# A change to a kernel

A Trainium2 kernel in raw Bass. Each change is traced through the code before it is run; then its result is given, and at the end why.

## The inputs

From the reference program:

~~~python
D_MODEL = 1024
BATCH = 1
SEQ = 1024
DEPTH = 1
RET_HEADS = 4
RET_DK = 128
RET_DV = 256
RET_CHUNK = 128
RET_QK = RET_HEADS * RET_DK
RET_V = RET_HEADS * RET_DV
ROPE_BASE = 10000.0
CONV_WIDTH = 1024
CONV_K = 3
IN_SPLITS = (RET_QK, RET_QK, RET_V, RET_V, CONV_WIDTH, CONV_WIDTH, CONV_WIDTH, D_MODEL, D_MODEL)
IN_WIDTH = 2 * RET_QK + 2 * RET_V + 3 * CONV_WIDTH + 2 * D_MODEL
PEER_HEADS = 8
PEER_NKEYS = 128
PEER_NEXPERTS = PEER_NKEYS * PEER_NKEYS
PEER_QDIM = 256
PEER_HALF = PEER_QDIM // 2
PEER_TOPK = 16
PEER_TOK_BLOCK = 128
PLE_DIM = 256
EPS = 1e-6
kernel_name = "hybrid_retention_shortconv_peer_block"
_drawn_inputs = setup_inputs
def setup_inputs(seed: int = 0) -> dict:
    key = jax.random.key(seed)
    ks = jax.random.split(key, 24)
    f32 = jnp.float32
    nrm = lambda k, shape, scale: jax.random.normal(k, shape, f32) * scale
    return {
        "x": nrm(ks[0], (BATCH, SEQ, D_MODEL), 1.0),
        "p": nrm(ks[1], (DEPTH, BATCH, SEQ, PLE_DIM), 1.0),
        "g_mix": 1.0 + nrm(ks[2], (DEPTH, D_MODEL), 0.01),
        "w_in": nrm(ks[3], (DEPTH, D_MODEL, IN_WIDTH), D_MODEL ** -0.5),
        "conv_w": nrm(ks[4], (DEPTH, CONV_K, CONV_WIDTH), CONV_K ** -0.5),
        "conv_b": nrm(ks[5], (DEPTH, CONV_WIDTH), 0.01),
        "w_ret_up": nrm(ks[6], (DEPTH, RET_V, D_MODEL), RET_V ** -0.5),
        "w_conv_up": nrm(ks[7], (DEPTH, CONV_WIDTH, D_MODEL), CONV_WIDTH ** -0.5),
        "w_out": nrm(ks[8], (DEPTH, D_MODEL, D_MODEL), D_MODEL ** -0.5),
        "g_ffn": 1.0 + nrm(ks[9], (DEPTH, D_MODEL), 0.01),
        "w_peer_q": nrm(ks[10], (DEPTH, D_MODEL, PEER_HEADS * PEER_QDIM), D_MODEL ** -0.5),
        "peer_k1": nrm(ks[11], (DEPTH, PEER_HEADS, PEER_NKEYS, PEER_HALF), PEER_HALF ** -0.5),
        "peer_k2": nrm(ks[12], (DEPTH, PEER_HEADS, PEER_NKEYS, PEER_HALF), PEER_HALF ** -0.5),
        "peer_u": nrm(ks[13], (DEPTH, PEER_NEXPERTS, D_MODEL), D_MODEL ** -0.5),
        "peer_v": nrm(ks[14], (DEPTH, PEER_NEXPERTS, D_MODEL), 0.5),
        "g_ple": 1.0 + nrm(ks[15], (DEPTH, D_MODEL), 0.01),
        "w_ple_proj": nrm(ks[16], (DEPTH, PLE_DIM, D_MODEL), PLE_DIM ** -0.5),
        "w_ple_gate": nrm(ks[17], (DEPTH, D_MODEL, D_MODEL), D_MODEL ** -0.5),
        "g_final": 1.0 + nrm(ks[18], (D_MODEL,), 0.01),
    }
def setup_inputs(seed=0):
    import zlib
    import numpy as np
    out = dict(_drawn_inputs(seed))
    spreads = {}
    factors = {'conv_b': 3.753, 'g_ffn': 2.716, 'g_ple': 8.0, 'g_final': 5.812}
    for name, (base, spread) in spreads.items():
        noise = np.random.default_rng([zlib.crc32(name.encode()), seed]).standard_normal(out[name].shape)
        drawn = base * np.exp(spread * noise) if base else spread * noise
        out[name] = __import__('jax').numpy.asarray(drawn.astype(out[name].dtype))
    for name, factor in factors.items():
        out[name] = (out[name] * factor).astype(out[name].dtype)
    return out
~~~

## The kernel

This version passes the check below. Parts that the changes do not touch are left out, as marked.

~~~python
import collections
from contextlib import ExitStack
import numpy as np
import concourse.bass as bass
from concourse import mybir
F32 = mybir.dt.float32
F32R = mybir.dt.float32r
BF16 = mybir.dt.bfloat16
U32 = mybir.dt.uint32
ALU = mybir.AluOpType
ACT = mybir.ActivationFunctionType
AX_X = mybir.AxisListType.X
P = 128
D = 1024
T = 1024
DC = D // P
HALF = 512
HEADS, DK, DV = 4, 128, 256
CHUNK = 128
NCH = T // CHUNK
PH, NKEYS, TOPK = 8, 128, 16
# ... lines 22 to 25 left out
NE = NKEYS
R_PAIR = 0
M1_PAIR = R_PAIR + 3 * HEADS
C_PAIR = M1_PAIR + DC
M2_PAIR = C_PAIR + 3 * DC // 2
O_PAIR = M2_PAIR + DC
Q_PAIR = O_PAIR + DC // 2
S1 = Q_PAIR + PH
A_PAIR = 2 * S1
B_PAIR = A_PAIR + NE // 2
P_PAIR = B_PAIR + NE // 2
F_PAIR = P_PAIR + 1
PAIRS = F_PAIR + DC // 2 - S1
# ... lines 39 to 42 left out
NS = 3
TS = NS * P
TDN = T - TS
ND = TT - NS
# ... lines 47 to 49 left out
EG = 4
NGRP = NE // EG
LEAD = 16
SPAN = 18
UDOTS = NS * P
DOTS = 2 * UDOTS
WIDTH = (TS, TDN)
START = (0, TS)
CHUNKS = (TS // CHUNK, TDN // CHUNK)
# ... lines 59 to 65 stand in the diff
ACC = (0, 1, 0)
# ... lines 67 to 73 stand in the diff
RING_B = (3, 4, 5, 7, 8, 9, 10, 11, 12)
def tile_of(m):
    return LEAD + SPAN * (m // 16) + m % 16 + 1
def row_homes():
    homes, before, turn, last, used = [], [], [], {}, collections.Counter()
    for k in range(DOTS):
        ring = RING if k < due(SHIFT_ROWS) else RING_END if k < A_DOTS else RING_B
        home = min(ring, key=lambda r: last.get(r, -1))
        homes.append(home)
# ... lines 83 to 94 left out
        self.uses, self.filled0, self.before = uses, filled, before
# ... lines 96 to 108 left out
SCRATCH_S1 = (SCRATCH_R[0], SCRATCH_R[1] + 2 * PH)
# ... lines 110 to 136 left out
def build(nc, x_t, p_t, stream, u_rows, v_rows, key_t, gains, conv_c, rope, head_c, shape_c, out_t,
          score_d, act_d, gate_d, res_d):
    with ExitStack() as ctx:
# ... lines 140 to 143 left out
        base = (nc.sbuf_base + 31) // 32 * 32
# ... lines 145 to 153 left out
        set1 = base
# ... lines 155 to 168 left out
        s_idx = lay("s_idx", [P, NS, P], U32)
        lay = region(ring0)
        raw = lay("raw", [P, 2, D], F32)
        w_hi = lay("w_hi", [P, 2, D], F32R)
        w_lo = lay("w_lo", [P, 2, D], F32R)
# ... lines 174 to 176 left out
        for ps in range(2):
# ... lines 178 to 204 left out
        for ps in range(2):
# ... lines 206 to 225 left out
        s_top = lay("s_top", [P, NS, PH, TOPK], F32)
        lay = region(set2 + 48 * 1024)
        atok = [lay(f"atok{t}", [P, D], F32) for t in range(2)]
        s_ix = lay("s_ix", [P, NS, PH, 3 * TOPK], U32)
        lay = region(set2 + 61 * 1024)
        s_gate = lay("s_gate", [P, NS, P], F32)
        s_dot = lay("s_dot", [P, NS, P], F32)
        lay = region(set2 + 30 * 1024)
        keys0 = lay("keys0", [P, 2 * PH, NKEYS], F32)
# ... lines 235 to 241 left out
        sc = lay("sc", [P, NS, 2 * PH, NKEYS], F32)
        lay = region(set1 + 40 * 1024)
        s_eq = lay("s_eq", [P, PH * TOPK, TOPK], BF16)
        s_pos = [lay(f"s_pos{i}", [P, PH, TOPK], U32) for i in range(2)]
        s_picked = lay("s_picked", [P, 3, P], F32)
        s_gsum = lay("s_gsum", [P, PH], F32)
        lay = region(set1)
        scores = lay("scores", [P, PH * 2, NKEYS], F32)
# ... lines 250 to 253 left out
        keys1 = lay("keys1", [P, 2 * PH, NKEYS], F32)
        qrow, keys = [hot[:, 0:2, 0:TS], qrow1], [keys0, keys1]
        lay = region(tmp0)
        eq = lay("eq", [P, PH * TOPK, TOPK], BF16)
# ... lines 258 to 261 left out
        sel_ix = lay("sel_ix", [P, PH, 3 * TOPK], U32)
        sel_v = lay("sel_v", [P, PH, TOPK], F32)
        pos = [lay(f"pos{i}", [P, PH, TOPK], U32) for i in range(2)]
        picked = lay("picked", [P, 3, P], F32)
        gsum = lay("gsum", [P, PH], F32)
# ... lines 267 to 303 left out
        raw_in = [sem("raw_in0"), sem("raw_in1")]
        hi_made = sem("hi_made")
        tile_split = sem("tile_split")
        tile_done = sem("tile_done")
# ... lines 308 to 347 left out
        tops_ready = sem("tops_ready")
        exp_done = sem("exp_done")
# ... lines 350 to 386 left out
        def _(sp):
            def load(pair, s):
                sp.dma_start(raw[:, s, :], stream[bass.ds(2 * pair + s, 1)].rearrange("a p n -> p (a n)")) \
                    .then_inc(raw_in[s], 16)
# ... lines 391 to 407 left out
            with sp.Fori(1, S1) as pair:
                for s in range(2):
                    sp.wait_ge(tile_split, 2 * pair + s - 1)
                    load(pair, s)
            with sp.Fori(0, S1) as i:
                for s in range(2):
                    sp.wait_ge(tile_split, 2 * S1 + 2 * i + s - 1)
                    load(i, s)
            with sp.Fori(S1, B_PAIR - S1) as row:
                for s in range(2):
                    sp.wait_ge(tile_split, 2 * S1 + 2 * row + s - 1)
                    load(row, s)
            for s in range(2):
                sp.wait_ge(tile_split, 2 * B_PAIR + s - 1)
                load(B_PAIR - S1, s)
            with sp.Fori(1, NE // 2 + 1) as i:
                for s in range(2):
                    sp.wait_ge(v_split, 2 * i + s - 1)
                    load(B_PAIR - S1 + i, s)
            with sp.Fori(0, DC // 2) as i:
                for s in range(2):
                    sp.wait_ge(tile_split, F_TILE + 2 * i + s - 1)
                    load(F_PAIR - S1 + i, s)
# ... lines 431 to 433 left out
            sp.wait_ge(out_st, 16 * DC)
        @block.gpsimd
        def _(pool):
            def split(pair, s, tile, peeled):
                pool.wait_ge(raw_in[s], 16 * pair + 16)
                if not peeled:
                    pool.wait_ge(tile_done, tile - 1)
                pool.sem_inc(passed_pool, 1)
                pool.tensor_copy(w_hi[:, s, :], raw[:, s, :]).then_inc(hi_made, 1)
# ... lines 443 to 448 stand in the diff
                    pool.tensor_tensor(dst_lo[:, c, :], src[:, c % 4, :], dst_hi[:, c, :].bitcast(F32),
                                       ALU.subtract).then_inc(norm_lo[1], 1)
            at_row = [0]
            def gather():
                k = at_row[0]
                at_row[0] += 1
                t, n = divmod(k % UDOTS, P)
                if k == 0:
                    pool.wait_ge(idx_ready, NS)
                    pool.wait_ge(atok_in, 2)
                if k == A_DOTS:
                    pool.wait_ge(tile_done, 2 * B_PAIR)
                    for q in act_st:
                        pool.wait_ge(q, 16 + 16 * (NE // 2))
# ... lines 463 to 468 left out
            split(0, 0, 0, True)
            split(0, 1, 1, True)
            odd_rows(0, 0, a_lo[0], a_hi[0], rowb[0])
            with pool.Fori(1, Q_PAIR + 1) as pair:
                for s in range(2):
                    split(pair, s, 2 * pair + s, False)
            odd_rows(1, 3 * DC, mix_lo[0], mix_hi[0], rowb[0])
            with pool.Fori(Q_PAIR + 1, Q_PAIR + NORM_TURN + 1) as pair:
                for s in range(2):
                    split(pair, s, 2 * pair + s, False)
            odd_rows(2, 4 * DC, a_lo[1], a_hi[1], rowb[1])
            with pool.Fori(Q_PAIR + NORM_TURN + 1, S1) as pair:
# ... lines 481 to 487 stand in the diff
                    gather()
            pool.wait_ge(tile_done, 2 * B_PAIR)
            for n in range(NE):
                pool.wait_ge(v_hi_made, n + 1)
                pool.tensor_tensor(v_lo[n // EG % 2][:, n % EG, :], raw[:, n % 2, :],
                                   v_hi[n // EG % 2][:, n % EG, :].bitcast(F32), ALU.subtract).then_inc(v_split, 1)
                if n >= EG:
                    for _ in range(3 if n % EG == EG - 1 else 2):
# ... lines 496 to 499 left out
            pool.wait_ge(h_ready, NE)
            pool.wait_ge(dot_done, DOTS)
            for s in range(2):
                split(P_PAIR, s, P_TILE + s, False)
            for s in range(2):
                split(F_PAIR, s, F_TILE + s, False)
            odd_rows(4, 8 * DC + 2, b_lo, b_hi, rowb[2])
            with pool.Fori(1, DC // 2) as i:
                for s in range(2):
                    split(F_PAIR + i, s, F_TILE + 2 * i + s, False)
        @block.tensor
        def _(pe):
            def tile_mm(tile, use, s, rhs_hi, rhs_lo, ready=None, norm=None, amid=None, parts=FULL):
                pe.wait_ge(tile_split, tile + 1)
                pe.wait_ge(main_drained[s], use + 1)
                for c in range(DC):
# ... lines 516 to 521 left out
                    for wt, rows in ((w_hi, rhs_hi), (w_hi, rhs_lo), (w_lo, rhs_hi)):
                        for dst, src, n in parts:
                            last = pe.matmul(main[s][:, dst:dst + n],
                                             wt[:, s, c * P:(c + 1) * P],
                                             rows[:, c, src:src + n],
                                             start=(c == 0 and wt is w_hi and rows is rhs_hi),
                                             stop=(c == DC - 1 and wt is w_lo))
                last.then_inc(tile_done, 1)
# ... lines 530 to 564 left out
            def head(h, ps, first=False):
                m = retention_scratch(h, ps)
                tile, use, heads = 2 * S1 * ps + 6 * h, S1 * ps + 3 * h, HEADS * ps + h
                at, hi, lo = PARTS[ps], a_hi[ps], a_lo[ps]
                tile_mm(tile, use, 0, hi, lo, norm=2 * ps if first else None, parts=at)
                if not first:
# ... lines 571 to 574 left out
                if not first:
                    out_part(m, h, ps, 1)
                tile_mm(tile + 2, use + 1, 0, hi, lo, parts=at)
                if not first:
# ... lines 579 to 589 left out
                if not first:
# ... lines 591 to 604 left out
            def key_scores(h, s, ps):
                m = query_scratch(h, ps)
                pe.wait_ge(main_drained[s], S1 * ps + Q_PAIR + h + 2)
# ... lines 608 to 612 left out
            def queries(h, ps, first=False):
                pair = S1 * ps + Q_PAIR + h
                tile_mm(2 * pair, pair, 0, mix_hi[ps], mix_lo[ps], norm=1 + 2 * ps if first else None, parts=PARTS[ps])
                if not first:
                    key_scores(h - 1, 1, ps)
                tile_mm(2 * pair + 1, pair, 1, mix_hi[ps], mix_lo[ps], parts=PARTS[ps])
                key_scores(h, 0, ps)
            def mixers(ps):
                base, at = S1 * ps, PARTS[ps]
                head(0, ps, True)
                if ps == 0:
                    with pe.Fori(1, HEADS) as h:
# ... lines 625 to 637 left out
                def of_a(pair, s, **more):
                    tile_mm(2 * pair + s, pair, s, a_hi[ps], a_lo[ps], parts=at, **more)
                def of_mix(pair, s, **more):
                    tile_mm(2 * pair + s, pair, s, mix_hi[ps], mix_lo[ps], parts=at, **more)
                of_a(base + M1_PAIR, 0, amid=variance)
                of_mix(base + M1_PAIR, 1, ready=2 * DC * ps)
                with pe.Fori(1, DC) as n:
                    of_a(base + M1_PAIR + n, 0)
                    of_mix(base + M1_PAIR + n, 1)
                with pe.Fori(0, DC // 2) as i:
                    for k in range(6):
                        of_a(base + C_PAIR + 3 * i + k // 2, k % 2)
                of_a(base + M2_PAIR, 0)
                pe.wait_ge(z_used, DC * ps + DC + 1)
                of_mix(base + M2_PAIR, 1)
                with pe.Fori(1, DC) as n:
                    of_a(base + M2_PAIR + n, 0)
                    of_mix(base + M2_PAIR + n, 1)
                with pe.Fori(0, DC // 2) as i:
                    for s in range(2):
                        of_a(base + O_PAIR + i, s, ready=2 * DC * ps + DC if s == 0 else None)
# ... lines 659 to 666 left out
            pe.wait_ge(main_drained[0], Q_PAIR + 1)
# ... lines 668 to 673 left out
            pe.wait_ge(atok_saved, NS)
# ... lines 675 to 678 left out
            with pe.Fori(STAT_TURN + 1, PH) as h:
                queries(h, 0)
            key_scores(PH - 1, 1, 0)
# ... lines 682 to 688 left out
            with pe.Fori(1, PH) as h:
                queries(h, 1)
            key_scores(PH - 1, 1, 1)
            def quarter(m, first=None):
                for w in range(2):
                    pe.wait_ge(oh_act, 2 * m + w + 1)
                    pe.wait_ge(gates_drained, 2 * m + w + 1)
                    if w == 0 and first is not None:
                        pe.wait_ge(sel_drained, first + 1)
# ... lines 698 to 707 left out
            def expert_tile(pair, s):
                tile_mm(2 * pair + s, pair, s, mix_hi[1], mix_lo[1], parts=DENSE)
            pe.wait_ge(scr_drained[1], query_scratch(PH - 1, 1).drained("s1"))
            with pe.Fori(0, LEAD // 2) as i:
                for s in range(2):
                    expert_tile(A_PAIR + i, s)
            with pe.Fori(0, ND) as j:
                for k in range(SPAN):
                    expert_tile(A_PAIR + LEAD // 2 + SPAN // 2 * j + k // 2, k % 2)
                    if k == 0:
                        select(j)
                    elif k <= 16:
                        quarter(16 * j + k - 1, first=j if k == 1 else None)
            with pe.Fori(0, (NE - LEAD - SPAN * ND) // 2) as i:
                for s in range(2):
                    expert_tile(A_PAIR + (LEAD + SPAN * ND) // 2 + i, s)
# ... lines 724 to 741 left out
            with pe.Fori(0, TURN_AT // 2) as i:
# ... lines 743 to 756 left out
            with pe.Fori((TURN_AT + 2) // 2, NGRP // 2 - 1) as i:
# ... lines 758 to 763 left out
            def ple_part(n):
                s = n % 2
                if n % 4 == 0:
                    pe.wait_ge(tile_split, P_TILE + n // 4 + 1)
                    pe.wait_ge(row_lo, 4 * DC + 2)
                pe.wait_ge(main_drained[s], P_MAIN + n // 2 + 1)
                for c in range(2):
                    col = (n % 4 * 2 + c) * P
                    for wt, pt in ((w_hi, p_hi), (w_hi, p_lo), (w_lo, p_hi)):
                        for half in range(2):
                            last = pe.matmul(main[s][:, half * HALF:(half + 1) * HALF],
                                             wt[:, n // 4, col:col + P], pt[:, c, half * HALF:(half + 1) * HALF],
                                             start=(c == 0 and wt is w_hi and pt is p_hi),
                                             stop=(c == 1 and wt is w_lo))
                last.then_inc(tile_done if n % 4 == 3 else ple_filled, 1)
            ple_part(0)
            ple_part(1)
            pe.wait_ge(s_added, NS)
# ... lines 782 to 784 left out
            with pe.Fori(0, DC // 2) as i:
# ... lines 786 to 789 left out
        def _(act):
# ... lines 791 to 794 left out
                act.activation(sqb[ps][:, c % 2, :], src, ACT.Square).then_inc(sq_done, 1)
            def rough_rstd(ps, slot, done, count):
                act.activation(nt0[ps][:, :], slot[:, 0:(TS, TDN, T)[ps]], ACT.Ln, bias=eps_t[:, 0:1]).then_inc(done, 1)
                act.wait_ge(done, count + 1)
                act.activation(nt0[ps][:, :], nt0[ps][:, :], ACT.Exp, scale=-0.5).then_inc(done, 1)
            def norm_std(norm, ps, slot):
                act.wait_ge(stat_filled, norm + 1)
                rough_rstd(ps, scr[slot], std_done, 2 * norm)
            def hi_rows(dst, norm, ps):
# ... lines 804 to 809 stand in the diff
            act.sem_inc(gate_st[1], 16)
            act.sem_inc(score_st[0], 16)
            act.sem_inc(score_st[1], 16)
            def load_head(hc):
                act.dma_start(headc[:, :], hc[:, 0:2 * CHUNK]).then_inc(headc_in, 16)
                act.dma_start(headz[:, :], hc[:, 2 * CHUNK:2 * CHUNK + 2]).then_inc(headc_in, 16)
            act.wait_ge(ones_set, 3)
            for c in range(DC):
                act.wait_ge(x_in[0][c], 16)
# ... lines 819 to 822 left out
            def ret_hi(cs, ps):
                for c in cs:
                    act.wait_ge(ret_ready, 8 * ps + 2 * (c // 2) + 3)
                    act.copy(mix_hi[ps][:, c, :], res_row(c, ps)).then_inc(row_hi, 1)
            def head(h, ps, first=False, last=False):
                m = retention_scratch(h, ps)
                tile, heads, w = 2 * S1 * ps + 6 * h, HEADS * ps + h, WIDTH[ps]
                if not first:
                    for e in range(2):
                        act.wait_ge(scr_filled, m.filled(f"o{e}"))
                        act.wait_ge(ret_ready, 2 * heads - 1)
                        act.copy(y[ps][:, e, :], scr[e][:, 0:w]).then_inc(scr_drained[e], 1)
                if last:
                    ret_hi(range(0, 3), ps)
                if not last:
                    if not first:
                        act.wait_ge(states_ready, heads)
                        load_head(head_c[bass.ds(h, 1)].rearrange("a p n -> p (a n)"))
                    act.wait_ge(tile_done, tile + 3)
                    act.copy(alike(vrow[ps][:, :], ps), cols(main[0], ps)).then_inc(main_drained[0], 1)
                if not first:
# ... lines 844 to 853 left out
                if not first:
                    act.wait_ge(scr_filled, m.filled("var"))
                    rough_rstd(ps, scr[1], gstd_done, 2 * (heads - 1))
                if not last:
                    act.wait_ge(scr_filled, m.filled("v0"))
                    act.copy(vtok[ps][:, :, 0:P], scr[0][:, 0:w].rearrange("p (n k) -> p n k", n=CHUNKS[ps])) \
                        .then_inc(scr_drained[0], 1)
                    act.wait_ge(tile_done, tile + 4)
                    act.copy(alike(vrow[ps][:, :], ps), cols(main[1], ps)).then_inc(main_drained[1], 1)
                    act.wait_ge(tile_done, tile + 5)
                    if not first:
# ... lines 865 to 867 left out
                    act.copy(vtok[ps][:, :, P:DV], scr[1][:, 0:w].rearrange("p (n k) -> p n k", n=CHUNKS[ps])) \
                        .then_inc(scr_drained[1], 1)
                    act.wait_ge(tile_done, tile + 6)
                    act.activation(alike(g[ps][:, 1, :], ps), cols(main[1], ps), ACT.Sigmoid).then_inc(sig_ready, 1)
            def mixers(ps, after_heads):
                base = S1 * ps
                head(0, ps, first=True)
                if ps == 0:
                    with act.Fori(1, HEADS) as h:
                        head(h, ps)
                else:
                    for h in range(1, HEADS):
                        head(h, ps)
                head(HEADS, ps, last=True)
                ret_hi(range(4, DC), ps)
                after_heads()
                def gate(tile, merged):
                    act.wait_ge(tile_done, tile + 1)
                    act.wait_ge(merged_done, merged)
                    act.activation(alike(sg[ps][:, :], ps), cols(main[0], ps), ACT.Sigmoid) \
                        .then_inc(main_drained[0], 1)
# ... lines 889 to 904 stand in the diff
                for c in range(DC):
                    act.wait_ge(row_lo, 2 * DC * ps + DC + c + 1)
                    act.dma_start(res_row(c, ps), x_t[c * P:(c + 1) * P, START[ps]:START[ps] + WIDTH[ps]]) \
                        .then_inc(x_in[ps][c], 16)
# ... lines 909 to 914 stand in the diff
                norm_std(norm, ps, 1)
                act.dma_start(keys[ps][:, :, :], key_t).then_inc(keys_in, 16)
                hi_rows(mix_hi[ps], norm, ps)
# ... lines 918 to 923 stand in the diff
                act.dma_start(kept[:, cs, :], res[:, cs, 0:TS]).then_inc(res_st[cs.start // 2], 16)
            act.wait_ge(row_turned, DC)
            for t, slot in ((2, main[0]), (0, scr[0]), (1, scr[1])):
                act.copy(atok[t][:, :], slot[:, :]).then_inc(atok_saved, 1)
            act.wait_ge(res_st[0], 16)
            def scores_in(h, s):
                m = query_scratch(h, 0)
                act.wait_ge(scr_filled, m.filled(f"s{s}"))
                act.copy(sc[:, :, 2 * h + s, :], scr[1][:, 0:TS].rearrange("p (t n) -> p t n", t=NS)) \
# ... lines 933 to 940 left out
            for h in range(1, PH):
# ... lines 942 to 952 left out
                    norm_std(2, 1, 0)
                if h > STAT_TURN + 1:
                    for c in range(4 * (h - STAT_TURN - 2), min(DC, 4 * (h - STAT_TURN - 1))):
                        act.wait_ge(row_made, 2 * DC + c + 1)
                        act.copy(a_hi[1][:, c, :], rowb[1][:, c % 4, :]).then_inc(row_hi, 1)
            scores_in(PH - 1, 1)
            def tokens_up():
                m = retention_scratch(HEADS, 1)
                act.wait_ge(scr_drained[0], m.drained("mean"))
                act.wait_ge(scr_drained[1], m.drained("var"))
                act.copy(scr[1][:, :], atok[0][:, :]).then_inc(atok_in, 1)
                act.copy(scr[0][:, :], atok[1][:, :]).then_inc(atok_in, 1)
                for t in range(NS):
                    act.wait_ge(tops_ready, t + 1)
                    act.activation(s_top[:, t, :, :], s_top[:, t, :, :], ACT.Exp).then_inc(exp_done, 1)
            mixers(1, tokens_up)
            def scores_out(h, s):
                m = query_scratch(h, 1)
                act.wait_ge(scr_filled, m.filled(f"s{s}"))
                act.wait_ge(score_st[s], 16 * h + 16)
                act.copy(stage[:, s, :], scr[1][:, 0:TDN]).then_inc(scr_drained[1], 1)
                act.wait_ge(scr_drained[1], m.drained(f"s{s}"))
                act.dma_start(score_d[:, :, bass.ds(2 * h + s, 1), :].rearrange("t p a n -> p t (a n)"),
                              stage[:, s, :].rearrange("p (t n) -> p t n", t=ND)).then_inc(score_st[s], 16)
            query(0, 0, 1)
            query(0, 1, 1)
            scores_out(0, 0)
            with act.Fori(1, PH) as h:
# ... lines 981 to 984 left out
            scores_out(PH - 1, 1)
            def softmax(n, values):
                act.wait_ge(tops_ready, n + 1)
                act.activation(values[:, :, :], values[:, :, :], ACT.Exp).then_inc(exp_done, 1)
            def load_scores(j):
                act.dma_start(scores[:, :, :], score_d[j].rearrange("p h n -> p h n")).then_inc(score_in, 16)
            for s in range(2):
                act.wait_ge(score_st[s], 16 * PH + 16)
            load_scores(0)
            def gelu(e):
                s = e % 2
                act.wait_ge(tile_done, 2 * A_PAIR + e + 1)
# ... lines 997 to 1000 left out
                act.wait_ge(main_drained[s], A_PAIR + e // 2 + 2)
                act.dma_start(act_d[e], actb[:, s, :]).then_inc(act_st[s], 16)
            def weigh_hots(m):
                j, q = divmod(m, 16)
# ... lines 1005 to 1011 left out
            def gates_out(m):
# ... lines 1013 to 1016 left out
                for w in range(2):
                    at = 8 * (m % 4) + 4 * w
                    act.wait_ge(gates_filled, 2 * m + w + 3)
                    act.copy(buf[:, :, at:at + 4].rearrange("p e t -> p t e"),
# ... lines 1021 to 1036 left out
            def v_cast(n):
                b, k = divmod(n, EG)
                act.wait_ge(raw_in[n % 2], 16 * (B_PAIR + n // 2) + 16)
                act.copy(v_hi[b % 2][:, k, :], raw[:, n % 2, :]).then_inc(v_hi_made, 1)
            def h_cast(b, k):
                act.wait_ge(h32_ready, EG * b + k + 1)
                act.copy(h_hi[b % 2][:, k, :], h32[b % 2][:, k, :]).then_inc(hhi_ready, 1)
            swap_at = min(m for m in range(16 * ND) if due(2 * S1 + tile_of(m) - 1) > 2 * P)
            for e in range(NE):
# ... lines 1046 to 1051 stand in the diff
                    load_scores(1)
                if 0 <= j < ND:
                    if 1 <= k <= 16:
                        gates_out(16 * j + k - 1)
                    if k < 16:
                        weigh_hots(16 * j + k)
                        if 16 * j + k == swap_at:
                            act.wait_ge(dot_done, 2 * P)
                            act.copy(scr[0][:, :], atok[2][:, :]).then_inc(atok_in, 1)
                            sparse_gelu(1)
                    if k == SPAN - 1 and j + 1 < ND:
                        softmax(NS + j + 1, sel_v)
# ... lines 1064 to 1067 left out
                if e == NE - 5:
# ... lines 1069 to 1071 left out
                if e == NE - 4:
# ... lines 1073 to 1075 left out
                if e == NE - 2:
# ... lines 1077 to 1079 left out
            act.wait_ge(tile_done, 2 * B_PAIR)
# ... lines 1081 to 1089 left out
            for b in range(NGRP - 1):
                act.wait_ge(b_filled, DC * b + 8)
                if b == 5:
                    act.wait_ge(dot_done, UDOTS + P)
                    act.copy(out0[:, :], scr[0][:, :]).then_inc(s_out, 1)
                if b == TURN_AT - 1:
                    act.wait_ge(dot_done, UDOTS + 2 * P)
                    act.copy(rows[13][:, :], scr[1][:, :]).then_inc(s_out, 1)
# ... lines 1098 to 1106 left out
            act.copy(rows[9][:, :], scr[0][:, :]).then_inc(s_out, 1)
# ... lines 1108 to 1110 left out
            for c in range(2):
                act.wait_ge(p_in[c], 16)
                act.copy(p_hi[:, c, :], p_raw[:, c, :]).then_inc(row_hi, 1)
            def ple_out(n):
                s = n % 2
                if n % 4 == 3:
                    act.wait_ge(tile_done, P_TILE + n // 4 + 1)
                else:
                    act.wait_ge(ple_filled, n - n // 4 + 1)
                act.copy(ple[:, n, :], main[s][:, :]).then_inc(main_drained[s], 1)
            act.wait_ge(s_added, NS)
# ... lines 1122 to 1129 left out
            for c in range(DC):
                act.wait_ge(row_made, 4 * DC + c + 1)
                act.copy(b_hi[:, c, :], rowb[2][:, c % 4, :]).then_inc(row_hi, 1)
                if c % 2:
                    ple_out(4 + c // 2)
            with act.Fori(0, DC // 2) as i:
                for s in range(2):
                    act.wait_ge(tile_done, F_TILE + 2 * i + s + 1)
# ... lines 1138 to 1145 left out
        def _(dve):
# ... lines 1147 to 1167 left out
            def norm_rows(norm, ps, first, which, dst_lo, dst_hi, spare=lambda: None):
# ... lines 1169 to 1177 left out
                for c in range(0, DC, 2):
                    if c + 2 < DC:
                        row(c + 2)
                    dve.wait_ge(row_hi, first + c + 1)
                    dve.tensor_tensor(dst_lo[:, c, :], rowb[ps][:, c % 4, :], dst_hi[:, c, :].bitcast(F32),
                                      ALU.subtract).then_inc(norm_lo[0], 1)
# ... lines 1184 to 1235 left out
            def rank_sparse(n):
                h, t = divmod(n, NS)
                dve.wait_ge(sc_in, 2 * h + 2)
                return rank((sc[:, t, 2 * h, :], sc[:, t, 2 * h + 1, :]), s_v16, s_left, s_cand, s_candl,
                            lambda a, at: s_ix[:, t, h, a * TOPK + at:a * TOPK + at + 8],
                            lambda at: s_top[:, t, h, at:at + 8])
            def sparse_parts():
                for n in range(NS * PH):
# ... lines 1244 to 1246 left out
            def rank_some(n):
                for _ in range(n):
                    next(parts, None)
            def pick_begin(values, sums):
                settled()
                steps.then(dve.tensor_copy(sums[:, :], values[:, :, 0:1].rearrange("p h a -> p (h a)")))
                steps.then(dve.tensor_tensor(values, values, sums[:, :].unsqueeze(2).to_broadcast([P, PH, TOPK]),
                                             ALU.subtract))
                dve.sem_inc(tops_ready, 1)
            def pick_places(ix, at):
                settled()
                places = ix[:, :, 2 * TOPK:3 * TOPK]
                steps.mark(dve.tensor_scalar(at[0][:, :, :], places, 4, None, ALU.logical_shift_right))
                steps.mark(dve.tensor_scalar(at[1][:, :, :], places, TOPK - 1, None, ALU.bitwise_and))
            def pick_key(ix, at, same, dst, which, between=lambda: None):
                same4 = same[:, :, :].rearrange("p (h k) a -> p h k a", h=PH)
                settled()
                steps.mark(dve.tensor_tensor(
                    same[:, :, :],
                    at[which][:, :, :].rearrange("p h k -> p (h k)").unsqueeze(2).to_broadcast([P, PH * TOPK, TOPK]),
                    iota[:, 0:TOPK].unsqueeze(1).to_broadcast([P, PH * TOPK, TOPK]), ALU.is_equal))
                between()
                settled()
                steps.mark(dve.tensor_tensor(
                    same4, same4,
                    ix[:, :, which * TOPK:(which + 1) * TOPK].unsqueeze(2).to_broadcast([P, PH, TOPK, TOPK]), ALU.mult))
                between()
                settled()
                steps.mark(dve.tensor_reduce(dst[:, which, :], same[:, :, :], AX_X, ALU.add))
            def pick_end(n, values, sums, dst):
                dve.wait_ge(exp_done, n + 1)
                settled()
                steps.then(dve.tensor_reduce(sums[:, :], values, AX_X, ALU.add))
# ... lines 1280 to 1290 stand in the diff
                pick_end(t, s_top[:, t, :, :], s_gsum, s_gate[:, t, :])
                settled()
                dve.sem_inc(idx_ready, 1)
            at_dot = [0]
            def dot(left_to_do=1):
                for _ in range(left_to_do):
                    k = at_dot[0]
                    at_dot[0] += 1
                    if k >= DOTS:
                        return
                    t, n = divmod(k % UDOTS, P)
# ... lines 1302 to 1340 left out
            def lo_of(ps, first, dst_lo, dst_hi, cs=range(DC)):
                for c in cs:
                    dve.wait_ge(row_hi, 4 * DC * ps + first + c + 1)
                    dve.tensor_tensor(dst_lo[:, c, :], res_row(c, ps), dst_hi[:, c, :].bitcast(F32), ALU.subtract) \
                        .then_inc(row_lo, 1)
            def head(h, ps, first=False, last=False):
                m = retention_scratch(h, ps)
                heads, n_ch, w = HEADS * ps + h, CHUNKS[ps], WIDTH[ps]
                tile, use = 2 * S1 * ps + 6 * h, S1 * ps + 3 * h
                if not last:
                    for s, dst in ((0, kT[ps]), (1, qT[ps])):
                        dve.wait_ge(tile_done, tile + s + 1)
                        if s and not first:
                            dve.wait_ge(scr_filled, m.filled("o1"))
                        if not (first and s == 0):
# ... lines 1356 to 1360 left out
                        if ps and s == 0:
                            rank_some(4)
                if not first:
# ... lines 1364 to 1367 left out
                    for e in range(2):
                        dve.tensor_tensor(y[ps][:, e, :], y[ps][:, e, :], scr[0][:, 0:w], ALU.subtract) \
# ... lines 1370 to 1384 left out
                if not first:
# ... lines 1386 to 1388 left out
                    if last:
                        lo_of(ps, DC, mix_lo[ps], mix_hi[ps], range(1, 4))
                    newton(ps, scr[1], gstd_done, 2 * heads, scr_drained[1], m.drained("var"))
                    for e in range(2):
                        steps.mark(dve.tensor_tensor(y[ps][:, e, :], y[ps][:, e, :], nt0[ps][:, :], ALU.mult))
                    settled()
                    for e in range(2):
                        dve.tensor_tensor(res_row(2 * (h - 1) + e, ps), y[ps][:, e, :], g[ps][:, e, :], ALU.mult) \
                            .then_inc(ret_ready, 1)
# ... lines 1398 to 1404 stand in the diff
                    dve.wait_ge(scr_filled, m.filled("kv"))
                    for n in range(3 + ps):
                        kv = scr[0][:, n * DV:(n + 1) * DV]
                        held = row_of(carry, h)
                        dst = held if ps == 0 and n == 2 else state[ps][:, n, :]
                        if n == 0 and ps == 0:
                            ins = dve.tensor_copy(dst, kv)
                        else:
                            ins = dve.scalar_tensor_tensor(dst, state[ps][:, n - 1, :] if n else held, headz[:, 1:2],
# ... lines 1414 to 1420 left out
                    if ps:
                        rank_some(3)
            def mixers(ps, spare):
                base = S1 * ps
                dve.wait_ge(rope_in[ps], 32)
                head(0, ps, first=True)
                if ps == 0:
                    with dve.Fori(1, HEADS) as h:
# ... lines 1429 to 1437 left out
                def gated(n):
                    pair = base + M1_PAIR + n
                    dve.wait_ge(main_drained[0], pair + 2)
                    dve.wait_ge(tile_done, 2 * pair + 2)
                    dve.tensor_tensor(alike(res_row(n, ps), ps), cols(main[1], ps), alike(sg[ps][:, :], ps),
                                      ALU.mult).then_inc(main_drained[1], 1)
                    dve.wait_ge(main_drained[1], pair + 2)
                    dve.sem_inc(merged_done, 1)
                    spare(2 * (M1_PAIR + n) + 1)
                def conv(i):
                    for k in range(2):
                        tiles = [3 * k, 3 * k + 1, 3 * k + 2]
                        s_ch, s_cb = tiles[1] % 2, tiles[2] % 2
                        pairs = [base + C_PAIR + 3 * i + t // 2 for t in tiles]
# ... lines 1452 to 1459 left out
                        dve.wait_ge(tile_done, 2 * pair_ch + s_ch + 1)
# ... lines 1461 to 1473 left out
                        dve.wait_ge(tile_done, 2 * pair_cb + s_cb + 1)
# ... lines 1475 to 1479 left out
                        dve.tensor_tensor(row_of(mix_lo[ps], j), zs[:, :], row_of(mix_hi[ps], j).bitcast(F32),
                                          ALU.subtract).then_inc(z_used, 1)
                        spare(2 * C_PAIR + 6 * i + 3 * k + 2)
                def merge(n):
                    pair = base + M2_PAIR + n
                    r = res_row(n, ps)
                    dve.wait_ge(main_drained[0], pair + 2)
                    dve.wait_ge(tile_done, 2 * pair + 2)
                    dve.tensor_tensor(alike(sg[ps][:, :], ps), cols(main[1], ps), alike(sg[ps][:, :], ps), ALU.mult) \
                        .then_inc(main_drained[1], 1)
                    dve.wait_ge(main_drained[1], pair + 2)
                    steps.then(dve.tensor_tensor(r, r, sg[ps][:, :], ALU.add))
                    dve.sem_inc(merged_done, 1)
                    if not isinstance(n, int) or n < DC - 1:
                        spare(2 * (M2_PAIR + n) + 1)
                def add_out(i):
                    norm = 1 + 2 * ps
                    for s in range(2):
                        r = res_row(2 * i + s, ps)
                        at = DC * norm + 2 * i + s
                        dve.wait_ge(tile_done, 2 * (base + O_PAIR + i) + s + 1)
# ... lines 1501 to 1505 left out
                        if not isinstance(i, int) or 2 * i + s < DC - 1:
                            spare(2 * (O_PAIR + i) + s)
                if ps == 0:
                    with dve.Fori(0, DC) as n:
                        gated(n)
                    dve.memset(pbuf[0][:, 0:2], 0.0).then_inc(ones_set, 1)
                    dve.wait_ge(ones_set, 4)
                    with dve.Fori(0, DC // 2) as i:
                        inside = steps.enter(i, 2 * 4)
                        conv(i)
                        steps.leave(inside, DC // 2)
                    with dve.Fori(0, DC - 1) as n:
                        inside = steps.enter(n, 1)
# ... lines 1519 to 1531 stand in the diff
                        merge(n)
                dve.wait_ge(tile_done, 2 * (base + M2_PAIR + DC - 1) + 1)
                lo_of(ps, 2 * DC, a_lo[ps], a_hi[ps], range(DC - 1))
                merge(DC - 1)
                lo_of(ps, 2 * DC, a_lo[ps], a_hi[ps], range(DC - 1, DC))
                steps.then(dve.memset(nt2[ps][:, :], 0.0))
                for c in range(DC):
                    dve.wait_ge(x_in[ps][c], 32)
                if ps == 0:
                    with dve.Fori(0, DC // 2) as i:
# ... lines 1542 to 1549 left out
            for c in range(DC):
                add_square(2, c, 1)
                if c % 4 == 3:
                    rank_some(8)
            norm_rstd(2, 1, 0)
            norm_rows(2, 1, 4 * DC, 0, a_lo[1], a_hi[1], lambda: rank_some(3))
            rank_some(44)
            mixers(1, lambda tile: dot_until(due(tile)))
            for tile in range(2 * Q_PAIR, 2 * S1):
                dve.wait_ge(tile_done, 2 * S1 + tile)
                dot_until(due(tile - 1))
            def hots(m, w):
                j, q = divmod(m, 16)
# ... lines 1563 to 1579 left out
            def pick(n):
                ix, values = sel_ix[:, :, :], sel_v[:, :, :]
                pick_begin(values, gsum)
                pick_places(ix, pos)
                pick_key(ix, pos, eq, picked, 0)
                pick_key(ix, pos, eq, picked, 1)
# ... lines 1586 to 1588 left out
            dve.wait_ge(tile_done, 2 * A_PAIR)
# ... lines 1590 to 1592 left out
            for j in range(ND + 1):
                if j < ND:
                    dve.wait_ge(score_in, 16 * j + 16)
                for h in range(PH):
                    if j:
# ... lines 1598 to 1602 left out
                        dot_until(due(2 * S1 + tile_of(m) - 1))
                    elif h:
                        dot_until(due(2 * S1 + 2 * h - 2))
# ... lines 1606 to 1608 left out
                    if j:
                        for w in range(2):
                            hots(m + 1, w)
                        dot_until(due(2 * S1 + tile_of(m + 1) - 1))
                if j == 3:
                    weigh_sparse(1)
                if j < ND:
                    pick(NS + j)
# ... lines 1617 to 1626 left out
            def lo_of_group(b, k):
                u = b % 2
                dve.wait_ge(hhi_ready, EG * b + k + 1)
                dve.tensor_tensor(h_lo[u][:, k, :], h32[u][:, k, :], h_hi[u][:, k, :].bitcast(F32), ALU.subtract) \
# ... lines 1631 to 1658 left out
            for c in range(2):
                dve.wait_ge(row_hi, 8 * DC + c + 1)
                dve.tensor_tensor(p_lo[:, c, :], p_raw[:, c, :], p_hi[:, c, :].bitcast(F32), ALU.subtract) \
# ... lines 1662 to 1670 left out
            with dve.Fori(0, DC // 2) as i:
# ... lines 1672 to 1709 left out
def kernel(x, p, g_mix, w_in, conv_w, conv_b, w_ret_up, w_conv_up, w_out, g_ffn, w_peer_q, peer_k1,
# ... lines 1711 to 1728 left out
    u_tiles = a(peer_u)[0].reshape(NE, P, DC, P).transpose(0, 3, 2, 1).reshape(NE, P, D)
    ple_tiles = weight_tiles(a(w_ple_proj)[0]).reshape(2, 4, P, PLE).transpose(0, 2, 1, 3).reshape(2, P, D)
    stream = np.concatenate([
        np.stack(parts), w_o, weight_tiles(a(w_peer_q)[0]), u_tiles, a(peer_v)[0].reshape(NE, P, D),
# ... lines 1733 to 1736 left out
    arrays = {
# ... lines 1738 to 1742 left out
        "key_t": keys.transpose(3, 0, 1, 2).reshape(P, 2 * PH, NKEYS),
# ... lines 1744 to 1751 left out
    score_d = nc.dram_tensor("score_d", (ND, P, 2 * PH, NKEYS), F32, kind="Internal").ap()
    act_d = nc.dram_tensor("act_d", (NE, P, TDN), F32, kind="Internal").ap()
# ... lines 1754 to 1758 left out
~~~

## The check

Each version is built for the chip and then run in the instruction-level simulator with its race detector on. The run must end, and the outputs must be finite and agree with the reference within bounds. A version can fail by a data race, a semaphore race, a deadlock, NaN or inf, wrong values, a read of memory that it has not written, or a refusal by the build. The simulator fills memory that was never written with NaN and refuses most reads of bytes that still belong to an earlier tile.

## Change 1, to the kernel above

~~~diff
--- before.py
+++ after.py
@@ -59,7 +59,8 @@
 FULL = ((0, 0, HALF), (HALF, HALF, HALF))
 PARTS = (((0, 0, TS),), ((0, 0, HD), (HALF, HD, HD)))
 DENSE = PARTS[1]
-PICKED_AT = 30
+PICKED_AT = 41
+ACT_CASTS = 2 * (S1 + M1_PAIR) + 2
 STAT_TURN = 2
 TURN_AT = 22
 NORM_TURN = 5
@@ -67,7 +68,8 @@
 LAST_ROWS = 2 * S1 + NE - 8
 SHIFT_ROWS = 2 * S1 + NE - 24
 def due(tile):
-    return max(0, 5 * (min(tile, LAST_ROWS) - PICKED_AT) // 2)
+    early = max(0, 3 * (min(tile, 2 * S1) - PICKED_AT))
+    return early + max(0, 5 * (min(tile, LAST_ROWS) - 2 * S1) // 2)
 A_DOTS = due(LAST_ROWS)
 RING = tuple(range(8))
 RING_END = (3, 4, 5, 6, 7)
@@ -443,6 +445,10 @@
                 pool.wait_ge(hi_made, tile + 1)
                 pool.tensor_tensor(w_lo[:, s, :], raw[:, s, :], w_hi[:, s, :].bitcast(F32), ALU.subtract) \
                     .then_inc(tile_split, 1)
+            def low_half(s, tile):
+                pool.wait_ge(hi_made, tile + 1)
+                pool.tensor_tensor(w_lo[:, s, :], raw[:, s, :], w_hi[:, s, :].bitcast(F32), ALU.subtract) \
+                    .then_inc(tile_split, 1)
             def odd_rows(norm, first, dst_lo, dst_hi, src):
                 for c in range(1, DC, 2):
                     pool.wait_ge(row_hi, first + c + 1)
@@ -481,7 +487,10 @@
                 for s in range(2):
                     split(pair, s, 2 * pair + s, False)
             for tile in range(2 * S1, 2 * B_PAIR):
-                split(tile // 2, tile % 2, tile, False)
+                if tile < ACT_CASTS:
+                    split(tile // 2, tile % 2, tile, False)
+                else:
+                    low_half(tile % 2, tile)
                 if tile == 2 * (S1 + Q_PAIR) + 1:
                     odd_rows(3, 7 * DC, mix_lo[1], mix_hi[1], rowb[1])
                 while at_row[0] < due(tile - 2 * S1):
@@ -804,6 +813,12 @@
                 for c in range(DC):
                     act.wait_ge(row_made, norm * DC + c + 1)
                     act.copy(dst[:, c, :], rowb[ps][:, c % 4, :]).then_inc(row_hi, 1)
+            def high_half(tile, pair, s):
+                act.wait_ge(raw_in[s], 16 * pair + 16)
+                act.wait_ge(tile_done, tile - 1)
+                act.copy(w_hi[:, s, :], raw[:, s, :]).then_inc(hi_made, 1)
+            def after(pair, s):
+                high_half(2 * pair + s + 2, pair + 1, s)
             act.sem_inc(act_st[0], 16)
             act.sem_inc(act_st[1], 16)
             act.sem_inc(gate_st[0], 16)
@@ -889,16 +904,25 @@
                 done = 3 * DC * ps
                 with act.Fori(0, DC) as n:
                     gate(2 * (base + M1_PAIR + n), done + n + 1)
+                    if ps:
+                        for s in range(2):
+                            after(base + M1_PAIR + n, s)
                 with act.Fori(0, DC // 2) as i:
                     for k in range(2):
                         pair = base + C_PAIR + 3 * i + (3 * k) // 2
                         act.wait_ge(tile_done, 2 * pair + k + 1)
                         act.wait_ge(merged_done, done + DC + 2 * i + k + 1)
                         act.copy(alike(sg[ps][:, :], ps), cols(main[k], ps)).then_inc(main_drained[k], 1)
+                        if ps:
+                            for tile in range(3 * k, 3 * k + 3):
+                                after(base + C_PAIR + 3 * i + tile // 2, tile % 2)
                         act.wait_ge(z_ready, DC * ps + 2 * i + k + 1)
                         act.copy(row_of(mix_hi[ps], 2 * i + k), z[ps][:, :]).then_inc(z_hi, 1)
                 with act.Fori(0, DC) as n:
                     gate(2 * (base + M2_PAIR + n), done + 2 * DC + n + 1)
+                    if ps:
+                        for s in range(2):
+                            after(base + M2_PAIR + n, s)
                 for c in range(DC):
                     act.wait_ge(merged_done, done + 2 * DC + c + 2)
                     act.copy(a_hi[ps][:, c, :], res_row(c, ps)).then_inc(row_hi, 1)
@@ -909,6 +933,8 @@
                 norm = 1 + 2 * ps
                 with act.Fori(0, DC // 2) as i:
                     for s in range(2):
+                        if ps:
+                            after(base + O_PAIR + i, s)
                         act.wait_ge(main_drained[s], base + O_PAIR + i + 2)
                         act.wait_ge(sq_added, DC * norm + 2 * i + s - 1)
                         act.activation(sqb[ps][:, s, :], res_row(2 * i + s, ps), ACT.Square).then_inc(sq_done, 1)
@@ -918,6 +944,8 @@
             def query(h, s, ps):
                 act.wait_ge(tile_done, 2 * (S1 * ps + Q_PAIR + h) + s + 1)
                 act.copy(alike(qrow[ps][:, s, :], ps), cols(main[s], ps)).then_inc(main_drained[s], 1)
+                if ps:
+                    after(S1 + Q_PAIR + h, s)
             mixers(0, lambda: None)
             kept = res_d.rearrange("p (c t) -> p c t", c=DC)
             for cs in (slice(0, 2), slice(2, DC)):
@@ -1046,6 +1074,8 @@
                 if e == 0:
                     sparse_gelu(0)
                 gelu(e)
+                if e + 2 < NE:
+                    after(A_PAIR + e // 2, e % 2)
                 j, k = divmod(e - LEAD, SPAN)
                 if e == LEAD - 1:
                     softmax(NS, sel_v)
@@ -1280,11 +1310,13 @@
                 steps.then(dve.reciprocal(sums[:, :], sums[:, :]))
                 steps.then(dve.tensor_tensor(dst.rearrange("p (h k) -> p h k", h=PH), values,
                                              sums[:, :].unsqueeze(2).to_broadcast([P, PH, TOPK]), ALU.mult))
-            def pick_sparse(t):
+            def pick_sparse(t, key):
                 ix = s_ix[:, t, :, :]
-                pick_places(ix, s_pos)
-                pick_key(ix, s_pos, s_eq, s_picked, 0)
-                pick_key(ix, s_pos, s_eq, s_picked, 1)
+                if key == 0:
+                    pick_places(ix, s_pos)
+                pick_key(ix, s_pos, s_eq, s_picked, key)
+                if key == 0:
+                    return
                 settled()
                 steps.mark(dve.scalar_tensor_tensor(s_idx[:, t, :], s_picked[:, 0, :], float(NKEYS), s_picked[:, 1, :],
                                                     ALU.mult, ALU.add))
@@ -1398,7 +1430,7 @@
                 if not last:
                     for e in range(2):
                         if ps:
-                            rank_some((14 if first else 5, 7)[e])
+                            rank_some((21 if first else 7, 8)[e])
                         dve.wait_ge(sig_ready, 2 * heads + e + 1)
                         dve.tensor_tensor(alike(g[ps][:, e, :], ps), alike(g[ps][:, e, :], ps), cols(main[e], ps),
                                           ALU.mult).then_inc(main_drained[e], 1)
@@ -1519,13 +1551,15 @@
                         merge(n)
                         steps.leave(inside, DC - 1)
                 else:
-                    rank_some(8 * NS * PH)
-                    for t in range(NS):
-                        pick_begin(s_top[:, t, :, :], s_gsum)
                     for n in range(DC):
                         gated(n)
-                        if n < NS:
-                            pick_sparse(n)
+                        if n < 2:
+                            rank_some(10 if n == 0 else 8 * NS * PH)
+                        if n == 1:
+                            for t in range(NS):
+                                pick_begin(s_top[:, t, :, :], s_gsum)
+                        if 2 <= n:
+                            pick_sparse(*divmod(n - 2, 2))
                     for i in range(DC // 2):
                         conv(i)
                     for n in range(DC - 1):
~~~

### Trace

1. The hunks in order.
   - `PICKED_AT` goes from 30 to 41, and `ACT_CASTS = 2 * (S1 + M1_PAIR) + 2` is new.
   - `due` gets a slope of 3 up to tile `2 * S1`, then 5/2. `A_DOTS` and `row_homes` follow from it.
   - Pool: `low_half(s, tile)` waits on `hi_made`, writes `w_lo` and increments `tile_split`. It has no cast, no `passed_pool` and no `tile_done` wait. The tile loop uses it from `ACT_CASTS` on.
   - ScalarE: `high_half` and `after` wait on `raw_in` and `tile_done`, write `w_hi` and increment `hi_made`. They are called in the M1, conv, M2, O and query parts of pass 1 and in the expert loop.
   - VectorE: `pick_sparse(t, key)` is split by key, and the `rank_some` counts in the heads rise to 21/7 and 8.
   - VectorE, `mixers(1)`: the remaining ranking, the three `pick_begin` calls (`tops_ready`) and the picks move from before `gated(0)` to inside the `gated` loop.

2. Constants. M1_PAIR = 12, C_PAIR = 20, M2_PAIR = 32, O_PAIR = 40, Q_PAIR = 44, S1 = 52, A_PAIR = 104, B_PAIR = 168. `ACT_CASTS` = 2 * 64 + 2 = 130. The first call is `after(64, 0)`, which gives tile 130, pair 65, slot 0. In the expert loop the last call has e = 125: `after(166, 1)` gives tile 335 = 2 * B_PAIR - 1. Tiles 130 to 335 are each cast once if the middle has no gap.

3. Is there a gap in the middle? M1 covers pairs 64 to 71 and casts tiles 130 to 145. Conv covers pairs 72 to 83, with tiles `3 * k` to `3 * k + 2` per half, and casts 146 to 169. M2 casts 170 to 185, O casts 186 to 193, the queries cast 194 to 209 and the experts cast 210 to 335. The sequence is whole and ascending. `w_hi` is F32R in SBUF and `raw` is F32 in SBUF, and a ScalarE copy between them is legal for the engine.

4. Is `w_hi[:, s, :]` overwritten while TensorE reads it? `high_half(130)` waits `tile_done` >= 129, so tile 128, the last user of slot 0, has finished. For tile 131 the value is 130, so tile 129 has finished. The tile_done waits close this. The next `raw` load into the slot waits on `tile_split`, which Pool increments after its subtract has waited for the cast. That closes as well.

5. `hi_made` now has two incrementers. Can `high_half(130)` increment before Pool's cast of tile 129? Pool's `split(..., 129)` waits `tile_done` >= 128 and then waits `hi_made` >= 130. ScalarE's cast of 130 waits for tile 128 done and for a load gated by `tile_split` >= 129, which is tile 128's split. Neither covers Pool's cast of 129. So Pool's wait for 130 could be met by ScalarE's increment. This is a possible semaphore race, provided that ScalarE reaches that line.

6. Gathers. `due(41)` = 0 and `due(42)` = 3, so Pool's first gather comes after tile 104 + 42 = 146. It waits `idx_ready` >= 3 and `atok_in` >= 2. The picks run as `divmod(n - 2, 2)`: n = 2 gives (0, 0), n = 3 gives (0, 1), and n = 7 gives (2, 1). So all three `idx_ready` increments come by `gated(7)`, which needs tile 143. 143 is below 146, so Pool's wait makes no circle here, if `gated` runs at all.

7. Does `gated` run? The moved `pick_begin` holds `dve.sem_inc(tops_ready, 1)`. In the changed code VectorE first executes `gated(0)`, then `rank_some(10)`, then `gated(1)`, the rest of the ranking, and only then `pick_begin` three times. So `tops_ready` is 0 throughout `gated(0)`.

8. What does `gated(0)` wait for in pass 1? base = 52, so pair = 64, and the first line is `dve.wait_ge(main_drained[0], pair + 2)`, that is 66. TensorE's `tile_mm` for use 64 waits `main_drained[0]` >= 65 (`use + 1`), so 65 is the count of the drains before tile 128. The 66th is the drain of tile 128 itself. Its reader is `gate(2 * (base + M1_PAIR + n), ...)` on ScalarE, the Sigmoid of `cols(main[0], ps)` with `.then_inc(main_drained[0], 1)`.

9. When does ScalarE reach that `gate`? In its `mixers(ps, after_heads)` the order is `head(HEADS, ps, last=True)`, `ret_hi(range(4, DC), ps)`, `after_heads()`, and then the `act.Fori(0, DC)` loop with `gate`. Pass 1 is called as `mixers(1, tokens_up)`. The end of `tokens_up` is `for t in range(NS): act.wait_ge(tops_ready, t + 1)` with the Exp into `s_top`. With t = 0 it waits for `tops_ready` >= 1.

10. Could another increment lift `tops_ready`? The printed one is in `pick_begin`. It is reached from the moved lines and from `pick(n)`, which follows `mixers(1, ...)` on VectorE. The value that ScalarE asks for, 1, is the very first of the counter (`softmax(NS, sel_v)` later asks for NS + 1 = 4), so no earlier increment belongs to it. The larger `rank_some` counts in the heads only advance `parts`. The loop of `sparse_parts` is partly left out, but its printed ranking calls hold no `tops_ready`. The old code ran `pick_begin` before `gated(0)`, which is what released `tokens_up`.

11. Could ScalarE still issue the Sigmoid ahead of the waiting instruction? The Trainium skill's TensorE page gives ScalarE and VectorE strict FIFO queues. The wait on `tops_ready` stands before the Sigmoid in ScalarE's own stream, so it holds back everything behind it. VectorE's wait for 66 likewise stands before its increments.

12. The circle: ScalarE waits for `tops_ready` >= 1, which VectorE gives after `gated(1)`. VectorE waits in `gated(0)` for `main_drained[0]` >= 66, which ScalarE gives after `tokens_up`. TensorE computes tile 128, may finish 129, and stops at 130, whose cast comes from ScalarE. Pool stops in `low_half(130)`. No timing breaks the circle.

13. Weighing. The slot reuse, tile coverage and gather order close. The `hi_made` overlap of step 5 needs ScalarE past `gate`, and step 12 shows it never gets there, so that race is not reached. Whether a left-out wait on `passed_pool` expects more counts is undecided. The hang in pass 1's `tokens_up` against `gated(0)` is met on every schedule. The run is forecast to stop there.

Verdict before the run: it deadlocks (chance of passing: 3 in 100).

### Result

The version deadlocked.

~~~text
DeadlockException: Deadlock detected!
simulate(): machine quiescent with 20 timeline(s) still parked — deadlock:
  core 0 I-12755: parked on SemWait { wait: SyncWait { sync_type: semaphore, id: 165, ant_name: Some("tops_ready"), wait_mode: sem_ge_imm, wait_value: Some(1), wait_reg: None }, receive_overhead_ns: 8 }
  core 0 I-17718: parked on SemWait { wait: SyncWait { sync_type: semaphore, id: 105, ant_name: Some("main_drained0"), wait_mode: sem_ge_imm, wait_value: Some(66), wait_reg: None }, receive_overhead_ns: 11 }
  core 0 I-22867: parked on SemWait { wait: SyncWait { sync_type: semaphore, id: 103, ant_name: Some("tile_split"), wait_mode: sem_ge_reg, wait_value: None, wait_reg: Some("SP_tmp_244") }, receive_overhead_ns: 0 }
  core 0 I-658: parked on SemWait { wait: SyncWait { sync_type: semaphore, id: 102, ant_name: Some("hi_made"), wait_mode: sem_ge_imm, wait_value: Some(131), wait_reg: None }, receive_overhead_ns: 35 }
[cut]
~~~

## Trying a fix

Step 12 found it: ScalarE waits for `tops_ready` 1, VectorE for `main_drained0` 66, Pool for `hi_made` 131; the rest is cut. The Exps must follow `pick_begin` without holding back `gate`. Step 5's race then becomes reachable, and any left-out `passed_pool` wait likely needs the old counts.

~~~diff
--- before.py
+++ after.py
@@ -448,4 +448,5 @@
             def low_half(s, tile):
                 pool.wait_ge(hi_made, tile + 1)
+                pool.sem_inc(passed_pool, 1)
                 pool.tensor_tensor(w_lo[:, s, :], raw[:, s, :], w_hi[:, s, :].bitcast(F32), ALU.subtract) \
                     .then_inc(tile_split, 1)
@@ -903,9 +904,17 @@
                         .then_inc(main_drained[0], 1)
                 done = 3 * DC * ps
-                with act.Fori(0, DC) as n:
-                    gate(2 * (base + M1_PAIR + n), done + n + 1)
-                    if ps:
+                if ps == 0:
+                    with act.Fori(0, DC) as n:
+                        gate(2 * (base + M1_PAIR + n), done + n + 1)
+                else:
+                    act.wait_ge(hi_made, ACT_CASTS)
+                    for n in range(DC):
+                        gate(2 * (base + M1_PAIR + n), done + n + 1)
                         for s in range(2):
                             after(base + M1_PAIR + n, s)
+                        if n == 2:
+                            for t in range(NS):
+                                act.wait_ge(tops_ready, t + 1)
+                                act.activation(s_top[:, t, :, :], s_top[:, t, :, :], ACT.Exp).then_inc(exp_done, 1)
                 with act.Fori(0, DC // 2) as i:
                     for k in range(2):
@@ -991,7 +1000,4 @@
                 act.copy(scr[1][:, :], atok[0][:, :]).then_inc(atok_in, 1)
                 act.copy(scr[0][:, :], atok[1][:, :]).then_inc(atok_in, 1)
-                for t in range(NS):
-                    act.wait_ge(tops_ready, t + 1)
-                    act.activation(s_top[:, t, :, :], s_top[:, t, :, :], ACT.Exp).then_inc(exp_done, 1)
             mixers(1, tokens_up)
             def scores_out(h, s):
~~~

ScalarE now serves `gate` 0 to 2 before it asks for `tops_ready`; `pick_begin` needs only `gated(1)`, and the first `pick_end` follows `gated(3)`, so no circle remains there. Waiting for `hi_made` 130 orders cast 130 after Pool's cast 129. Pool keeps one `passed_pool` count per tile. The risks are left-out `passed_pool` waits, and buffers sharing space with `sc` or `s_top`, whose ranking now ends later. Chance of passing: 66 in 100.

The patched version passed the check.

The pass confirms that the circle is gone and that no semaphore race is reported; the patched version was not run on a chip. The patch cures both faults. It gives up the `act.Fori` form of pass 1's first gate loop. The `passed_pool` line is a guess at left-out lines and was not tested alone. The wait for `hi_made` was not tested alone either: no run reported the race of step 5, which is read from the code. "The rest is cut" passes over a fourth printed wait, for `tile_split`. "`pick_begin` needs only `gated(1)`" is too narrow: the remaining ranking comes first as well.

## Why change 1 failed

The deciding rule is in the code: no engine may wait for an increment that depends on a later instruction of its own stream. Before the change, `pick_begin` stood ahead of `gated(0)` and protected `tokens_up`.

The second rule settles the handover in `hi_made`: for a wait for at least a count, an increment that the wait does not count, but that could meet it in place of one that it counts, races unless it is ordered after that wait or after the increments that the wait counted.

The Trainium skill's page on hangs names unsatisfiable waits as a cause, so a chip would hang too (not run).

The trace in hindsight. Steps 7 to 12 decided it. Step 8 is false in "65 is the count of the drains before tile 128": pairs 0 to 63 give 64 drains, and the count starts one higher, likely by a line not printed. The value 66 stands. Step 1 is false where it says that the picks move from before `gated(0)`: the old code already called `pick_sparse(n)` inside the `gated` loop, and only the remaining ranking and the `pick_begin` calls move into it. The verdict does not rest on this.

The second fault, that of step 5, was in the failing version but never reached. The patched version orders it with `act.wait_ge(hi_made, ACT_CASTS)`: Pool's 130 casts include that of tile 129, so ScalarE's first increment comes after all that Pool's wait for 130 counted. Step 13's doubt on `passed_pool` stays undecided, since the patched version restores its counts.

To carry over. When a semaphore increment is moved later in one engine's stream, list every wait on it and check that the instructions now ahead of the increment need nothing, directly or through another engine, that the waiting engine issues after its wait.
